# A change to a kernel

A Trainium2 kernel in raw Bass. Each change is traced through the code before it is run; then its result is given, and at the end why.

## The inputs

From the reference program:

~~~python
D_MODEL = 1024
BATCH = 1
SEQ = 512
DEPTH = 1
EPS = 1e-6
A_HEADS = 4
A_DK = 48
A_DV = 96
A_LOWRANK = 16
A_GATE_TAU = 16.0
A_CHUNK = 64
B_HEADS = 6
B_HEAD_DIM = 64
IDX_HEADS = 4
IDX_DIM = 32
B_TOPK_MAX = 256
B_QBLOCK = 32
C_HEADS = 6
C_HEAD_DIM = 64
C_PATTERNS = ((128, 1), (512, 4), (2048, 16))
C_QBLOCK = 128
D_WIDTH = 384
D_BLOCKS = 8
D_CONV = 4
D_C = 8.0
REL_BUCKETS = 32
REL_MAX_DIST = 2048
N_SOFTMAX_HEADS = B_HEADS + C_HEADS
N_BRANCH = 4
BRANCH_WIDTH = 384
MOE_GROUPS = 4
MOE_EXPERTS_PER_GROUP = 4
N_EXPERTS = MOE_GROUPS * MOE_EXPERTS_PER_GROUP
MOE_TOPK = 2
MOE_HIDDEN = 512
IN_SPLITS = (A_HEADS * A_DK, A_HEADS * A_DK, A_HEADS * A_DV, A_HEADS * A_DV, A_LOWRANK,
             B_HEADS * B_HEAD_DIM, B_HEADS * B_HEAD_DIM, B_HEADS * B_HEAD_DIM,
             IDX_HEADS * IDX_DIM, IDX_DIM, IDX_HEADS,
             C_HEADS * C_HEAD_DIM, C_HEADS * C_HEAD_DIM, C_HEADS * C_HEAD_DIM,
             D_WIDTH, D_WIDTH)
IN_TOTAL = sum(IN_SPLITS)
~~~

The reference program's inputs, by name, type and shape:

~~~text
x: float32 [1, 512, 1024]
w_in: float32 [1, 1024, 4404]
a_w2: float32 [1, 16, 192]
a_b2: float32 [1, 192]
a_gain: float32 [1, 384]
conv_w: float32 [1, 4, 384]
conv_b: float32 [1, 384]
lru_wr: float32 [1, 8, 48, 48]
lru_br: float32 [1, 384]
lru_wi: float32 [1, 8, 48, 48]
lru_bi: float32 [1, 384]
lru_lambda: float32 [1, 384]
w_gate: float32 [1, 4, 1024, 1024]
b_gate: float32 [1, 4, 1024]
w_branch: float32 [1, 4, 384, 1024]
w_out: float32 [1, 1024, 1024]
rel_bias: float32 [32, 12]
norm1: float32 [1, 1024]
norm2: float32 [1, 1024]
norm_f: float32 [1024]
moe_wrg: float32 [1, 1024, 4]
moe_brg: float32 [1, 4]
moe_wre: float32 [1, 1024, 16]
moe_bre: float32 [1, 16]
moe_wg: float32 [1, 16, 1024, 512]
moe_wu: float32 [1, 16, 1024, 512]
moe_wd: float32 [1, 16, 512, 1024]
~~~

## The kernel

This version passes the check below. Parts that the changes do not touch are left out, as marked.

~~~python
import math
from contextlib import ExitStack
import numpy as np
import concourse.bass as bass
from concourse import mybir
F32 = mybir.dt.float32
F16 = mybir.dt.float16
U32 = mybir.dt.uint32
I32 = mybir.dt.int32
ALU = mybir.AluOpType
ACT = mybir.ActivationFunctionType
AX = mybir.AxisListType
P = 128
T = 512
NT = T // P
D = 1024
KD = D // P
# ... lines 18 to 30 left out
GROUPS, EPG = 4, 4
NE = GROUPS * EPG
HID = 512
KH = HID // P
CAP = 96
# ... lines 36 to 38 left out
W16 = 1024.0
LAST = 2
# ... lines 41 to 47 stand in the diff
SKEW = 16
STEP = P // SKEW
# ... lines 50 to 62 left out
CHUNKS, CEND = [], {}
# ... lines 64 to 111 left out
STEPS = []
# ... lines 113 to 117 left out
ROUTED = NE - LAST
_at = STEPS.index(("u", ROUTED, 0))
STEPS[_at:_at + 4] = STEPS[_at + 2:_at + 4] + STEPS[_at:_at + 2]
CUT = STEPS.index(("d", NE - 1, 0))
def steps_to(kind, e):
    return STEPS.index((kind, e, 1)) + 1
def rel_bucket(dist):
    exact = BUCKETS // 2
    if dist < exact:
        return dist
# ... lines 128 to 134 stand in the diff
    sq[:, 0:P] = np.eye(P)
    r = np.arange(P)
    same = (r[:, None] // A_CHUNK) == (r[None, :] // A_CHUNK)
    sq[:, P:2 * P] = same & (r[None, :] >= r[:, None])
# ... lines 139 to 151 stand in the diff
    for j in range(n):
        dist = T - 1 - j
# ... lines 154 to 164 left out
def build(nc, d, out):
    ctx = ExitStack()
    with ctx:
        sems = {}
        def S(name):
            if name not in sems:
                sems[name] = ctx.enter_context(nc.semaphore(name))
            return sems[name]
        arena = ctx.enter_context(nc.sbuf_tensor("arena", [P, 49292], F32))
        def view(at, *shape):
            n = int(np.prod(shape))
            v = arena[:, at:at + n]
            if len(shape) == 2:
                v = v.rearrange("p (a b) -> p a b", b=shape[1])
            elif len(shape) == 3:
                v = v.rearrange("p (a b c) -> p a b c", b=shape[1], c=shape[2])
            return v
# ... lines 182 to 186 left out
        XS = 13312
        xs = view(XS, NT, D)
# ... lines 189 to 217 left out
        GR = 40076
# ... lines 219 to 233 left out
        hg = view(9216, NT, D)
# ... lines 235 to 245 left out
        EARLY, READY = 5, 10
        NS, NW = len(STAGE), len(SPLIT)
        SLOT = [*range(READY), *range(FIRST), READY, *range(FIRST, READY - 2), READY + 1]
        for _c in range(len(SLOT), len(STEPS)):
# ... lines 250 to 253 left out
            return max((i + 1 for i in range(c) if SLOT[i] == SLOT[c]), default=0)
        stage = [arena[:, STAGE[i]:STAGE[i] + CHUNK] for i in SLOT]
# ... lines 256 to 264 stand in the diff
        onehot_T = [arena[:, XS + 1536 + 256 * i:XS + 1536 + 256 * (i + 1)].bitcast(F16) for i in range(LAST)]
        yout = [arena[:, 9216 + D * i:9216 + D * (i + 1)] for i in range(2)]
        hgT = [[view(19456 + 512 * i + 256 * j, KH * CAP // 2).bitcast(F16) for j in range(2)] for i in range(2)]
        yg = [view(STAGE[SLOT[len(STEPS) - NS + t]], 2, D) for t in range(NT)]
        nf, nf_dense = arena[:, 48268:48268 + D], arena[:, 8192:8192 + D]
        y16 = [[arena[:, 9216 + D * i + 512 * j:9216 + D * i + 512 * (j + 1)].bitcast(F16) for j in range(2)] for i in range(2)]
        tok_iota = arena[:, 32768:32768 + T]
# ... lines 272 to 281 stand in the diff
        relb = sb("relb", [BUCKETS + 2, 2 * HEADS])
        NROW = 74
        rows = sb("rows", [NROW, P])
        cols = sb("cols", [P, NROW])
# ... lines 286 to 292 stand in the diff
        ones = sb("ones", [P, 1])
        eps = sb("eps", [P, 1])
        stat = sb("stat", [P, 4, NT])
        wa2 = sb("wa2", [A_RANK, 4 * 64])
        gain = sb("gain", [P, W])
        iw = sb("iw", [P, NT, IDX_HEADS])
        m8 = sb("m8", [P, 8])
        nmx = sb("nmx", [P, 4])
        lsum = sb("lsum", [P, 2, HEADS])
        rl = sb("rl", [P, 2, HEADS])
        ostat = sb("ostat", [P, NT * A_HEADS])
        wr = sb("wr", [P, KD, GROUPS + NE])
        rbias = sb("rbias", [P, GROUPS + NE])
        rt = sb("rt", [P, 16, NT, 4])
        gates = sb("gates", [P, NT, NE])
        rlog = sb("rlog", [P, NT, GROUPS + NE])
        beat = sb("beat", [P, 2, NT * (GROUPS + 1), EPG * EPG])
        beat_flat = beat[:, :, :, :].rearrange("p a b c -> p (a b c)")
# ... lines 311 to 322 stand in the diff
        sel16 = ctx.enter_context(nc.sbuf_tensor("sel16", [P, NT, NE], F16))
        selj = sb("selj", [P, 2, NT, NE])
        rank = ctx.enter_context(nc.sbuf_tensor("rank", [P, NT, NE], F16))
# ... lines 326 to 332 stand in the diff
        fits = ctx.enter_context(nc.sbuf_tensor("fits", [1, 1], I32))
        ps = [ctx.enter_context(nc.psum_tensor(f"bank{i}", [P, 512], F32)) for i in range(8)]
        main, aux, lgb = ps[0:2], ps[2:4], ps[4:6]
        oa_bank = ((ps[6], ps[7]), (ps[4], ps[5]))
# ... lines 337 to 352 stand in the diff
        def pad_columns(half_):
            return half_.rearrange("p (k a c) -> p k a c", a=2, c=64)
# ... lines 355 to 361 left out
        def split_views(c, halves):
            kind, _, _, width = CHUNKS[c]
# ... lines 364 to 378 left out
        def _(sp_):
            for t in range(NT):
                sp_.dma_start(xs[:, t, :], d["x"][0, t * P:(t + 1) * P, :]).then_inc(S(f"tokens_in{t}"), 16)
            def mixer_load(c):
                kind, name, col, width = CHUNKS[c]
                if c >= CS:
                    sp_.wait_ge(S("c_split"), c - CS + 1)
# ... lines 386 to 401 left out
            def stage_load(c):
                kind, e, hf = STEPS[c]
                k = 2 if kind == "d" else 4
                src = d["moe_w" + kind][0, e][k * P * hf:k * P * (hf + 1), :]
                src = src.rearrange("(k p) n -> p k n", k=k) if kind == "d" else src.rearrange("(p k) n -> p k n", k=k)
                sp_.dma_start(stage[c].rearrange("p (k n) -> p k n", k=k), src).then_inc(S(f"stage_landed{SLOT[c]}"), 16)
            for c in range(NC_):
                if c == CEND["early"] + 9:
                    sp_.wait_ge(S("o_done"), 2 * NT)
                    sp_.dma_start(hres, d["x"][0].rearrange("(t p) n -> p t n", p=P)).then_inc(S("xres_landed"), 16)
                    for e in range(EARLY):
                        stage_load(e)
                if CEND["cv"] + AHEAD <= c < CEND["cv"] + 2 * AHEAD:
                    i = c - CEND["cv"] - AHEAD
                    nothing = bass.AP(d["c_tab"].tensor, d["c_tab"].offset + (BUCKETS + 2) * (T + P), [(0, 2 * P), (1, D)])
                    sp_.dma_start(y_rows[2 * P * i:2 * P * (i + 1), :], nothing).then_inc(S(f"tokens_in{i}"), 16)
                mixer_load(c)
# ... lines 419 to 441 stand in the diff
                    sp_.wait_ge(S(f"y_stored{i}"), 16 * (ROUTED // 2))
                for t in range(NT):
                    sp_.wait_ge(S("split_done"), len(STEPS) - NS + t + 1)
# ... lines 445 to 455 stand in the diff
                        sp_.wait_ge(S("e_used"), e - 1)
                    s = e % 2
                    for w, name in ((wg, "moe_wg"), (wu, "moe_wu"), (wd, "moe_wd")):
                        sp_.dma_start(w[s], d[name][0, e].rearrange("(k p) n -> p k n", p=P)
                                      ).then_inc(S(f"e_landed{s}"), 16)
            for t in range(NT):
                sp_.wait_ge(S("y_done"), t + 1)
                sp_.dma_start(out[0, t * P:(t + 1) * P, :], onorm[:, t, :]).then_inc(S("stored"), 16)
            sp_.wait_ge(S("stored"), 16 * NT)
        @block.gpsimd
        def _(pool):
            pool.dma_start(cst[:, :], d["c_sq"][:, 0:NCST]).then_inc(S("cst_landed"), 16)
            pool.memset(rows[:, :], 0.0).then_inc(S("pool_step"), 1)
# ... lines 469 to 471 left out
            pool.dma_start(spread, d["c_sq"][:, NCST:]).then_inc(S("btab_landed"), 16)
            pool.memset(bd, 0.0).then_inc(S("pool_step"), 1)
            pool.memset(wa2[:, :], 0.0).then_inc(S("pool_step"), 1)
            pool.wait_ge(S("pool_step"), 3)
# ... lines 476 to 486 left out
            pool.dma_start(gain[:, :], d["a_gain"][0:1, :].to_broadcast([P, W])).then_inc(S("mixw_landed"), 16)
# ... lines 488 to 491 left out
            pool.dma_start(rbias[:, 0:GROUPS], d["moe_brg"][0:1, :].to_broadcast([P, GROUPS])).then_inc(S("wr_landed"), 16)
            pool.dma_start(rbias[:, GROUPS:], d["moe_bre"][0:1, :].to_broadcast([P, NE])).then_inc(S("wr_landed"), 16)
            pool.dma_start(cst16[:, :], d["c_half"]).then_inc(S("wr_landed"), 16)
# ... lines 495 to 499 left out
            for br in range(2):
                h0 = HEADS * (1 - br)
                for r in range(STEP):
                    toeplitz = bass.AP(scratch.tensor, scratch.offset + h0 * P * (T + P) + P - 1 - r,
                                       [(T + P - STEP, SKEW), (P * (T + P), HEADS), (1, T)])
                    pool.dma_start(bias[r:P:STEP, h0:h0 + HEADS, :], toeplitz).then_inc(S(f"bias_landed{br}"), 16)
            pool.wait_ge(S("o_done"), 2 * NT)
            pool.dma_start(gain2, d["norm2"][0:1, :].to_broadcast([P, D])).then_inc(S("gain2_landed"), 16)
# ... lines 508 to 518 stand in the diff
                        pool.dma_start(tok_iota, d["c_tab"][BUCKETS + 4:BUCKETS + 5, 0:T].to_broadcast([P, T])
# ... lines 520 to 534 stand in the diff
                        if e >= 2:
                            pool.wait_ge(S(f"y_stored{e % 2}"), 16 * (e // 2))
                        pool.indirect_dma_start(out=y_rows, out_offset=bass.IndirectOffsetOnAxis(ap=row_of[0:CAP, e:e + 1], axis=0),
# ... lines 538 to 544 stand in the diff
            def link(ins):
                state["step"] += 1
                ins.then_inc(S("act_step"), 1)
                act.wait_ge(S("act_step"), state["step"])
# ... lines 549 to 553 left out
            def csplit(c):
                kind, name, col, width = CHUNKS[c]
# ... lines 556 to 562 left out
            act.dma_start(n1rows[:, :], d["norm1"][0].rearrange("(a b) -> a b", b=P)).then_inc(S("n1_landed"), 16)
            act.wait_ge(S("memsets"), 4)
            link(act.activation(stat[:, 2, 0:1], ones[:, 0:1], ACT.Sqrt))
            def square(t):
                act.wait_ge(S(f"tokens_in{t}"), 16)
                act.activation(view(CVR + D * t, D), xs[:, t, :], ACT.Square,
                               accum_out=stat[:, 0, t:t + 1]).then_inc(S("ss_ready"), 1)
# ... lines 570 to 578 left out
            act.wait_ge(S("pool_step"), 1)
# ... lines 580 to 600 left out
            def tile_out(dst, scale=1.0, rows_=P, n=T):
# ... lines 602 to 605 left out
                kind = CHUNKS[c][0]
                drain_main(lambda b: act.activation(dst, b[0:rows_, 0:n] if kind != "R" else
# ... lines 608 to 656 left out
            for m, dst in ((0, tr), (1, ti)):
                for c in range(KW):
                    act.wait_ge(S("lru_full"), n + 1)
                    act.activation(dst[:, c, :], aux[n % 2][:, :], ACT.Tanh, scale=0.5,
                                   bias=half[:, 32 + 3 * m + c:33 + 3 * m + c]).then_inc(S("lru_tanh"), 1)
# ... lines 662 to 672 left out
            act.activation(sq_, sq_, ACT.Sqrt).then_inc(S("lru_sqrt"), 1)
# ... lines 674 to 676 left out
            act.activation(na, na, ACT.Ln, bias=ones[:, 0:1]).then_inc(S("gla_ln"), 1)
# ... lines 678 to 711 left out
            act.activation(ostat[:, :], ostat[:, :], ACT.Sqrt, scale=1.0 / A_DV, bias=eps[:, 0:1]).then_inc(S("oa_rms"), 1)
# ... lines 713 to 778 left out
            def split(c):
                act.wait_ge(S(f"stage_landed{SLOT[c]}"), landed(c))
                if c >= NW:
                    act.wait_ge(S("chunk_used"), c - NW + 1)
                act.activation(w_hi[c % NW], stage[c], ACT.Copy, scale=WSCALE).then_inc(S("hi_done"), 1)
            act.wait_ge(S("ml_done"), KD)
# ... lines 785 to 798 stand in the diff
                    act.wait_ge(S("c_split"), NC_)
                    for i in SPLIT_AT[m]:
                        split(i)
                drain_main(lambda b, m=m: act.activation(hgT_f[:, m % 2, :], b[:, :], ACT.Copy))
                if m <= KD - AHEAD and m in SPLIT_AT:
                    for i in SPLIT_AT[m]:
                        split(i)
# ... lines 806 to 813 stand in the diff
            act.activation(rt[:, 9, :, 0], rt[:, 8, :, 0], ACT.Exp).then_inc(S("rt_exp"), 1)
            def load_nf(to):
                act.dma_start(to, d["norm_f"].rearrange("(a n) -> a n", a=1).to_broadcast([P, D])).then_inc(S("nf_landed"), 16)
            def ending():
                def rms(t):
                    act.wait_ge(S("ss_ready"), NT // 2 + t + 1)
                    act.activation(stat[:, 2, t:t + 1], stat[:, 0, t:t + 1], ACT.Sqrt, scale=1.0 / D, bias=eps[:, 0:1]
                                   ).then_inc(S("rms_ready"), 1)
                for t in range(NT):
                    act.wait_ge(S("moe_done"), t + 1)
                    act.activation(onorm[:, t, :], hres[:, t, :], ACT.Square, accum_out=stat[:, 0, t:t + 1]).then_inc(S("ss_ready"), 1)
                    rms(t)
            act.wait_ge(S("path_known"), 1)
            fit = act.value_load(fits[:, :], min_val=0, max_val=1)
            with act.If(fit):
                def x_hi(e):
                    for j in range(2):
                        act.wait_ge(S("xgT_full"), 2 * e + j + 1)
# ... lines 832 to 834 left out
                                       ACT.Copy).then_inc(S("xhi_done"), 1)
# ... lines 836 to 841 stand in the diff
                            act.wait_ge(S("h_ready"), e)
                        act.activation(sgr, ps[2 * (e % 2)][:, 0:KH * CAP], ACT.Tanh, scale=0.5 / WSCALE).then_inc(S("sg_ready"), 1)
                        if e == NE - 1:
                            link(act.activation(stat[:, 2, 0:1], ones[:, 0:1], ACT.Sqrt))
                    if x_at(c):
                        x_hi(x_at(c))
                    if STEPS[c - 1][0] == "u" and STEPS[c - 1][2] and STEPS[c - 1][1] < NE - 1:
                        eh = STEPS[c - 1][1]
# ... lines 850 to 853 left out
                    if kind == "d" and hf:
                        act.wait_ge(S("chunk_used"), steps_to("d", e))
                        if e >= 2:
                            act.wait_ge(S(f"y_stored{e % 2}"), 16 * min(e // 2, ROUTED // 2))
                        for j in range(2):
                            if e < ROUTED:
                                act.activation(yout[e % 2][0:CAP, 512 * j:512 * (j + 1)], ps[4 + j][0:CAP, :], ACT.Copy,
                                               scale=1.0 / (WSCALE * HSCALE)).then_inc(S("y_out"), 1)
                            else:
# ... lines 863 to 876 stand in the diff
                n = 0
# ... lines 878 to 886 left out
        def _(pe):
# ... lines 888 to 937 left out
            pe.transpose(ps[7][:, 3 * P:3 * P + KD], n1rows[:, :], ident[0:KD, 0:KD]).then_inc(S("small_T"), 1)
# ... lines 939 to 1167 left out
            for m in range(KD + 2):
                if m < KD:
# ... lines 1170 to 1172 left out
                    last.then_inc(S("out_full"), 1)
                if 1 <= m <= KD:
                    pe.wait_ge(S("hg_ready"), m)
                    b = main_bank()
                    for t in range(NT):
                        last = pe.transpose(b[:, t * P:(t + 1) * P], hg[:, t, (m - 1) * P:m * P], ident)
                    main_full(last)
                if m >= 2:
# ... lines 1181 to 1184 left out
                                         start=(k == 0 and t == 0), stop=(k == KD - 1), skip_group_check=True)
                    last.then_inc(S("hgT_used"), 1)
# ... lines 1187 to 1196 stand in the diff
                for t in range(NT):
                    last = pe.matmul(near_token(e), onehot_near[e][:, t, :], told[:, t, 0:1, e],
                                     start=(t == 0), stop=(t == NT - 1))
                last.then_inc(S("token_full"), 1)
            pe.wait_ge(S("path_known"), 1)
            fit = pe.value_load(fits[:, :], min_val=0, max_val=1)
            with pe.If(fit):
                def all_tokens():
# ... lines 1205 to 1222 stand in the diff
                    pe.matmul(ps[2][:, :], w_hi[0][:, 0:P], w_hi[0][:, 0:512], start=True, stop=True)
                x_transposes(0)
                for c, (kind, e, hf) in enumerate(STEPS):
                    if kind == "d" and not hf:
# ... lines 1227 to 1232 left out
                        else:
                            pe.wait_ge(S("token_read"), NEAR + 1)
                    if kind == "g":
                        pe.wait_ge(S("xlo_done"), 2 * e + hf + 1)
                        if e >= 2 and not hf:
                            pe.wait_ge(S("h_ready"), e - 1)
                    if c >= CUT:
                        pe.wait_ge(S(f"stage_landed{SLOT[c]}"), landed(c))
# ... lines 1241 to 1248 left out
                    pe.wait_ge(S("split_done"), c + 1)
# ... lines 1250 to 1278 left out
                pe.wait_ge(S("onehot_ready"), NEAR + NT + 1 + LAST)
# ... lines 1280 to 1283 left out
                for t in range(NT):
                    if t == NT - 1:
# ... lines 1286 to 1292 stand in the diff
                        last = pe.transpose(b[:, t * P:(t + 1) * P], xs[:, t, c * P:(c + 1) * P], ident)
                    main_full(last)
                pe.wait_ge(S("main_empty"), MEND["x2T"])
                n = y = 0
                for e in range(NE):
# ... lines 1298 to 1310 left out
                    if e == 0:
                        pe.wait_ge(S("token_read"), NEAR)
# ... lines 1313 to 1323 left out
        def _(dve):
            state = {"chain": "dve_step", "step": 0, "sig": {}, "chunk": 0, "main_hi": 0, "bank": MEND["ag"]}
            def link(ins):
                state["step"] += 1
                ins.then_inc(S(state["chain"]), 1)
                dve.wait_ge(S(state["chain"]), state["step"])
            def new_chain(name, sig):
                state.update(chain=name, step=0, sig=dict(sig))
            def sig(name, ins):
                n = state["sig"][name] = state["sig"].get(name, 0) + 1
                ins.then_inc(S(name), 1)
                dve.wait_ge(S(name), n)
            def tell(name, ins):
                state["sig"][name] = state["sig"].get(name, 0) + 1
                ins.then_inc(S(name), 1)
            ts, tt, stt = dve.tensor_scalar, dve.tensor_tensor, dve.scalar_tensor_tensor
            def flat(v):
                s = v.shape
                if len(s) == 3:
                    return v.rearrange("p a b -> p (a b)")
                return v
            dve.memset(ones[:, :], 1.0).then_inc(S("memsets"), 1)
# ... lines 1346 to 1617 left out
            for n, (m, b_) in enumerate(TERMS):
# ... lines 1619 to 1635 left out
                if b_ == (2 if early else 0):
                    sig("merge_done", stt(merged[:, m, :], g_, 1.0, aux[n % 2][:, :], ALU.add, ALU.mult))
                else:
                    link(stt(gterm, g_, 1.0, aux[n % 2][:, :], ALU.add, ALU.mult))
                    sig("merge_done", tt(merged[:, m, :], merged[:, m, :], gterm, ALU.add))
                if early and b_ % 2:
                    advance(PAIR0[m, b_ - 1] + AHEAD + 1)
            merged_lo(KD - 1)
            dve.wait_ge(S("xres_landed"), 16)
            def split(c):
                dve.wait_ge(S("hi_done"), c + 1)
                tell("split_done", stt(w_lo[c % NW], stage[c], WSCALE, w_hi[c % NW], ALU.mult, ALU.subtract))
            dve.wait_ge(S("gain2_landed"), 32)
            for m in range(KD):
                advance(CEND["merge"] + m + AHEAD)
                for i in SPLIT_AT.get(m - 1, ()):
                    split(i)
                dve.wait_ge(S("out_full"), m + 1)
                h_ = hres[:, :, m * P:(m + 1) * P]
                sig("h_done", stt(h_, lgb[m % 2][:, :].rearrange("p (t c) -> p t c", c=P), 1.0 / WSCALE, h_, ALU.mult, ALU.add))
                tell("hg_ready", tt(hg[:, :, m * P:(m + 1) * P], h_,
                                   gain2[:, m * P:(m + 1) * P].unsqueeze(1).to_broadcast([P, NT, P]), ALU.mult))
            dve.wait_ge(S("ssq_ready"), NT * KD)
# ... lines 1659 to 1664 stand in the diff
            wide = [P, NT * (GROUPS + 1), EPG, EPG]
            other, own = v.unsqueeze(2).to_broadcast(wide), v.unsqueeze(3).to_broadcast(wide)
            ahead, lead = (beat[:, j, :, :].rearrange("p n (i j) -> p n i j", j=EPG) for j in range(2))
            link(tt(rlog[:, :, :], ps[6][:, 0:NT * nr].rearrange("p (t n) -> p t n", n=nr),
                    stat[:, 3, :].unsqueeze(2).to_broadcast([P, NT, nr]), ALU.mult))
            link(tt(rlog[:, :, :], rlog[:, :, :], rbias[:, :].unsqueeze(1).to_broadcast([P, NT, nr]), ALU.add))
# ... lines 1671 to 1680 stand in the diff
            def R1(i, j=0):
                return rt[:, i, :, j:j + 1]
# ... lines 1683 to 1706 stand in the diff
                link(dve.tensor_reduce(R1(11), R(2), axis=AX.X, op=ALU.add))
                link(dve.reciprocal(R1(11), R1(11)))
                link(ts(R1(12), R1(9), 1.0, None, ALU.add))
# ... lines 1710 to 1726 left out
            with dve.If(fit):
                new_chain("dve_step_body", before)
                def x_lo(e):
                    for j in range(2):
                        dve.wait_ge(S("xhi_done"), 2 * e + j + 1)
                        hi, lo = (v[:, 4 * j:4 * j + 4, :].rearrange("p a b -> p (a b)") for v in xgT[e % 2])
                        tell("xlo_done", tt(lo, ps[6 + j][:, 0:4 * CAP], hi, ALU.subtract))
# ... lines 1734 to 1746 left out
                def tell_lists():
                    weights()
                    link(dve.tensor_copy(told[:, :, 1, :], selj[:, 1, :, :]))
                    for j, w in enumerate((w1, w2)):
                        link(tt(selj[:, j, :, :], selj[:, j, :, :], w.to_broadcast([P, NT, NE]), ALU.mult))
                    link(tt(gates[:, :, :], selj[:, 0, :, :], selj[:, 1, :, :], ALU.add))
                    link(ts(gates[:, :, :], gates[:, :, :], W16, None, ALU.mult))
                    link(dve.tensor_copy(told[:, :, 2, :], gates[:, :, :]))
                    tell("onehot_ready", tt(told[:, :, 3, :], gates[:, :, :], told[:, :, 2, :], ALU.subtract))
                def all_slots():
                    dve.wait_ge(S("token_full"), NEAR + 1)
                    got = ps[4][0:CAP, 0:4 * NE].rearrange("p (e a) -> p a e", a=4)
                    link(dve.tensor_copy(slotw[0:CAP, :], got[:, 2, ROUTED:]))
# ... lines 1760 to 1774 stand in the diff
                        dve.wait_ge(S("chunk_used"), steps_to("u", e))
                        b0 = 2 * (e % 2)
                        link(stt(sgr, sgr, 1.0, ps[b0][:, 0:KH * CAP], ALU.add, ALU.mult))
                        tell("h_ready", stt(hid, sgr, 0.5 * HSCALE / WSCALE ** 2, ps[b0 + 1][:, 0:KH * CAP],
                                            ALU.mult, ALU.mult))
                    if STEPS[c - 1][0] == "u" and STEPS[c - 1][2] and STEPS[c - 1][1] < NE - 1:
# ... lines 1781 to 1794 stand in the diff
                def add_last(t):
# ... lines 1796 to 1829 left out
def kernel(**inputs):
# ... lines 1831 to 1840 left out
    d["x2_rows"] = nc.dram_tensor("x2_rows", (T, D), F32, kind="Internal").ap()
# ... lines 1842 to 1846 left out
~~~

## The check

Each version is built for the chip and then run in the instruction-level simulator with its race detector on. The run must end, and the outputs must be finite and agree with the reference within bounds. A version can fail by a data race, a semaphore race, a deadlock, NaN or inf, wrong values, a read of memory that it has not written, or a refusal by the build. The simulator fills memory that was never written with NaN and refuses most reads of bytes that still belong to an earlier tile.

## Change 1, to the kernel above

~~~diff
--- before.py
+++ after.py
@@ -41,7 +41,8 @@
 AHEAD = 4
 FIRST = 5
 LOOK = 5
-WARM = 12
+WARM = 6
+PRE = 1
 NEAR = 2
 SPLIT_AT = {1: (0,), 2: (1,), 3: (2,), 5: (3, 4)}
 NOWHERE = 2 * T
@@ -128,7 +129,7 @@
     big = exact + int(np.float32(np.log(np.float32(dist) / np.float32(exact)) / np.float32(math.log(MAX_DIST / exact))
                                  * np.float32(BUCKETS - exact)))
     return min(big, BUCKETS - 1)
-NCST = 3 * P + 20
+NCST = 3 * P + 40
 PACKED = {"pack": (("alr", A_RANK), ("iw", IDX_HEADS)), "ikpack": (("ik", IDX_DIM),)}
 def constants():
     sq = np.zeros((P, NCST + P), np.float32)
@@ -139,13 +140,15 @@
     sq[:, 2 * P:3 * P] = np.where(r[None, :] > r[:, None], BIG, 0.0)
     sq[:, 3 * P:3 * P + 4] = r[:, None] + P * np.arange(NT)[None, :]
     sq[:, 3 * P + 4:3 * P + 20] = np.where(np.tril(np.ones((EPG, EPG)), -1), 0.0, np.finfo(np.float32).tiny).reshape(-1)
+    sq[:, 3 * P + 20:3 * P + 40] = np.repeat([0.5, 1.5], [EPG, NE])
     for h in range(IDX_HEADS):
         for n in range(IDX_DIM):
             sq[n % 16 + 64 * (n // 16), NCST + IDX_DIM * h + n] = 1.0
-    half = np.zeros((P, 2 * P), np.float16)
-    half[:, 0:P] = r[:, None] < r[None, :]
+    half = np.zeros((P, 2 * P + CAP), np.float16)
+    half[:, 0:P] = (r[:, None] < r[None, :]) - float(NOWHERE) * np.eye(P)
     half[:, P:2 * P] = 1.0
-    numbers = np.repeat(np.arange(1, P + 1, dtype=np.float16), NE)[None, :]
+    half[:, 2 * P:] = np.arange(CAP) - NOWHERE
+    numbers = (np.repeat(np.arange(P), NE) - NOWHERE).astype(np.float16)[None, :]
     n = T + P
     tab = np.zeros((BUCKETS + 5, n), np.float32)
     tab[BUCKETS + 4, 0:T] = np.arange(T)
@@ -256,9 +259,9 @@
         w_hi = [arena[:, a:a + CHUNK // 2].bitcast(F16) for a, _ in SPLIT]
         w_lo = [arena[:, a:a + CHUNK // 2].bitcast(F16) for _, a in SPLIT]
         gain2 = arena[:, 48268:48268 + D]
-        onehot = view(9216, NT, CAP * (NE - NEAR) // 2).bitcast(F16).rearrange("p t (c e) -> p t c e", e=NE - NEAR)
+        onehot = view(9216, NT, P * NE // 2).bitcast(F16).rearrange("p t (c e) -> p t c e", e=NE)
         slots = view(19456, P * NE // 2).bitcast(F16).rearrange("p (c e) -> p c e", e=NE)
-        xg = arena[:, 8192:8192 + D]
+        xg = [arena[:, 8192:8192 + D], arena[:, 6144:6144 + D]]
         def token_half(v):
             return v.bitcast(F16).rearrange("p (k c) -> p k c", c=CAP)
         sgr, hid = view(XS + 768, KH * CAP), view(XS + 1152, KH * CAP)
@@ -272,10 +275,10 @@
         def sb(name, shape):
             return ctx.enter_context(nc.sbuf_tensor(name, shape, F32))
         cst = sb("cst", [P, NCST])
-        tokid, beaten_by = cst[:, 3 * P:3 * P + 4], cst[:, 3 * P + 4:3 * P + 20]
+        tokid, beaten_by, place_below = cst[:, 3 * P:3 * P + 4], cst[:, 3 * P + 4:3 * P + 20], cst[:, 3 * P + 20:3 * P + 40]
         spread = view(OT[3], P)
-        cst16 = ctx.enter_context(nc.sbuf_tensor("cst16", [P, 2 * P], F16))
-        earlier, allones = cst16[:, 0:P], cst16[:, P:2 * P]
+        cst16 = ctx.enter_context(nc.sbuf_tensor("cst16", [P, 2 * P + CAP], F16))
+        earlier, allones, places16 = cst16[:, 0:P], cst16[:, P:2 * P], cst16[:, 2 * P:]
         ident, glamask, future = cst[:, 0:P], cst[:, P:2 * P], cst[:, 2 * P:3 * P]
         btab = arena[0:BUCKETS + 2, CVR + 4608:CVR + 4608 + T + P]
         bias_rows = arena[0:2 * HEADS, CVR + 5248:CVR + 5248 + T + P]
@@ -286,7 +289,7 @@
         c_norm1, c_norm2, c_bgate = cols[:, 0:8], cols[:, 8:16], cols[:, 16:48]
         c_convw, c_convb, c_br, c_bi, c_lam, c_b2 = (cols[:, 48:60], cols[:, 60:63], cols[:, 63:66], cols[:, 66:69],
                                                      cols[:, 69:72], cols[:, 72:74])
-        n1rows = sb("n1rows", [KD, P])
+        n1rows = arena[0:KD, GR + 6144:GR + 6144 + P]
         n1cols = sb("n1cols", [P, KD])
         half = sb("half", [P, 38])
         sp = sb("sp", [P, 8, 3])
@@ -311,12 +314,18 @@
         xgT = [[token_half(view(XS + 384 * j, KD * CAP // 2)) for j in range(2)],
                [token_half(beat_flat[:, 0:KD * CAP // 2]), token_half(view(39436, KD * CAP // 2))]]
         onehot_near = [v.rearrange("p (t c) -> p t c", t=NT) for v in
-                       (beat_flat[:, KD * CAP // 2:(KD + NT) * CAP // 2].bitcast(F16), view(39820, NT * CAP // 2).bitcast(F16))]
+                       (beat_flat[:, KD * CAP // 2:KD * CAP // 2 + NT * P // 2].bitcast(F16), view(39820, NT * P // 2).bitcast(F16))]
         def x_at(c):
             kind, e, hf = STEPS[c]
-            if e + 1 < NE and hf and kind == ("u" if e < NEAR else "g"):
+            if c == 0:
+                return 1
+            if c == STEPS.index(("d", 0, 0)):
+                return 2
+            if NEAR <= e < NE - 1 and hf and kind == "g":
                 return e + 1
             return None
+        def x_gathered(e):
+            return xg[1] if e == 1 else xg[0]
         place = sb("place", [P, 3, NT, GROUPS + 1, EPG])
         etop = sb("etop", [P, 2, NT, NE])
         ssq = sb("ssq", [P, NT, KD])
@@ -326,7 +335,7 @@
         total = sb("total", [P, 2])
         wsel = sb("wsel", [P, 2, NT])
         told = ctx.enter_context(nc.sbuf_tensor("told", [P, NT, 4, NE], F16))
-        slotv = sb("slotv", [P, 3, NE])
+        slotv = sb("slotv", [P, 2, NE])
         slotw = sb("slotw", [P, LAST])
         row_of = ctx.enter_context(nc.sbuf_tensor("row_of", [P, NE], U32))
         token_of = ctx.enter_context(nc.sbuf_tensor("token_of", [P, NE], U32))
@@ -337,16 +346,16 @@
         sum_bank = ((ps[2], ps[3]), (ps[6], ps[7]), (ps[4], ps[5]), (ps[0], ps[1]))
         scratch, x2_rows, y_rows = d["bias_scratch"], d["x2_rows"], d["y_rows"]
         def near_token(e):
-            return ps[7][0:CAP, e:e + 1]
+            return ps[7][:, e:e + 1]
         def y_bank(e):
             return ps[0:2] if e == NE - 1 else ps[4:6]
         MIXW = 20 + 1 + 1
         block = ctx.enter_context(nc.Block())
         def onehot_views(t):
-            return (onehot[:, t, :, :], slots[:, 0:CAP, NEAR:], rank[:, t, NEAR:].unsqueeze(1).to_broadcast([P, CAP, NE - NEAR]))
+            return (onehot[:, t, 0:CAP, :], slots[:, 0:CAP, :], rank[:, t, :].unsqueeze(1).to_broadcast([P, CAP, NE]))
         def near_views(e):
-            return (onehot_near[e], slots[:, 0:CAP, e].unsqueeze(1).to_broadcast([P, NT, CAP]),
-                    rank[:, :, e].unsqueeze(2).to_broadcast([P, NT, CAP]))
+            return (onehot_near[e][:, :, 0:CAP], places16.unsqueeze(1).to_broadcast([P, NT, CAP]),
+                    ps[5][:, 0:NT * NE].rearrange("p (t e) -> p t e", e=NE)[:, :, e].unsqueeze(2).to_broadcast([P, NT, CAP]))
         def landed_count(c):
             return 16 * sum({"branch": 2, "pack": 3, "ikpack": 2}.get(CHUNKS[j][0], 1) for j in range(c % CS, c + 1, CS))
         PACK0 = KD * 2 * A_DK
@@ -419,23 +428,28 @@
             sp_.wait_ge(S("merge_done"), 4 * KD)
             for c in range(EARLY, READY - 2):
                 stage_load(c)
-            for c in range(READY, READY + FIRST - 1):
+            for c in range(READY, READY + FIRST):
                 sp_.wait_ge(S("split_done"), splits_ahead(c))
                 stage_load(c)
-            for t in range(NT):
-                sp_.wait_ge(S("x2_ready"), t + 1)
+            for t in (NT - 1, *range(NT - 1)):
+                if t == NT - 1:
+                    sp_.wait_ge(S("rstd2_ready"), 2)
+                else:
+                    sp_.wait_ge(S("x2_ready"), t + 1)
                 sp_.dma_start(x2_rows[t * P:(t + 1) * P, :], xs[:, t, :]).then_inc(S("x2_stored"), 16)
+            sp_.wait_ge(S("xg_landed"), 16)
+            stage_load(READY - 2)
             sp_.wait_ge(S("path_known"), 1)
             fit = sp_.value_load(fits[:, :], min_val=0, max_val=1)
             with sp_.If(fit):
-                sp_.wait_ge(S("xg_landed"), 16)
-                sp_.wait_ge(S("out_full"), KD)
-                for c in (READY - 2, READY - 1, *range(READY + FIRST - 1, len(STEPS))):
+                sp_.wait_ge(S("x2_stored"), 16 * NT)
+                stage_load(READY + FIRST)
+                sp_.wait_ge(S("xgT_full"), 4)
+                stage_load(READY - 1)
+                for c in range(READY + FIRST + 1, len(STEPS)):
                     if splits_ahead(c):
                         sp_.wait_ge(S("split_done"), splits_ahead(c))
-                    elif c == READY + FIRST:
-                        sp_.wait_ge(S("x2_stored"), 16 * NT)
-                    elif c > READY:
+                    else:
                         sp_.wait_ge(S("token_full"), NEAR + 1)
                     stage_load(c)
                 for i in range(2):
@@ -445,11 +459,9 @@
                     sp_.dma_start(yg[t], y_rows.rearrange("(j t p) n -> t p j n", j=2, p=P)[t]
                                   ).then_inc(S(f"tokens_in{t}"), 16)
             with sp_.Else():
-                for i in range(READY):
-                    if i < READY - 2:
-                        sp_.wait_ge(S(f"stage_landed{i}"), 32 if i < FIRST - 1 else 16)
-                sp_.wait_ge(S("out_full"), KD)
-                sp_.wait_ge(S("split_done"), FIRST)
+                for i in range(READY - 1):
+                    sp_.wait_ge(S(f"stage_landed{i}"), 32 if i < FIRST else 16)
+                sp_.wait_ge(S("split_done"), FIRST + PRE)
                 sp_.wait_ge(S("token_full"), NEAR)
                 for e in range(NE):
                     if e >= 2:
@@ -508,11 +520,22 @@
             pool.wait_ge(S("merge_done"), NBR * EARLY_M)
             pool.dma_start(slots.rearrange("p c e -> p (c e)"), d["c_slots"].to_broadcast([P, P * NE])).then_inc(S("gain2_landed"), 16)
             pool.wait_ge(S("out_full"), KD)
-            pool.memset(xg, 0.0).then_inc(S("xg_clear"), 1)
+            for v in xg:
+                pool.memset(v, 0.0).then_inc(S("pool_step"), 1)
+            pool.wait_ge(S("pool_step"), 5)
+            def gather_rows(e):
+                pool.indirect_dma_start(out=x_gathered(e)[0:CAP, :], out_offset=None, in_=x2_rows,
+                                        in_offset=bass.IndirectOffsetOnAxis(ap=token_of[0:CAP, e:e + 1], axis=0),
+                                        bounds_check=T - 1, oob_is_err=False).then_inc(S("xg1_landed" if e == 1 else "xg_landed"), 16)
+            pool.wait_ge(S("token_read"), 1)
+            pool.wait_ge(S("x2_stored"), 16 * NT)
+            gather_rows(0)
+            pool.wait_ge(S("token_read"), 2)
+            gather_rows(1)
             pool.wait_ge(S("path_known"), 1)
             fit = pool.value_load(fits[:, :], min_val=0, max_val=1)
             with pool.If(fit):
-                for n in range(ROUTED + 3):
+                for n in range(NEAR, ROUTED + 3):
                     if n == 4:
                         for t in range(NT):
                             pool.wait_ge(S(f"tokens_in{t}"), 32)
@@ -520,15 +543,10 @@
                                        ).then_inc(S("gain2_landed"), 16)
                     if n < NE:
                         e = n
-                        if e == 0:
-                            pool.wait_ge(S("xg_clear"), 1)
-                            pool.wait_ge(S("x2_stored"), 16 * NT)
-                        else:
-                            pool.wait_ge(S("xgT_full"), 2 * e)
-                        pool.wait_ge(S("token_read"), min(e, NEAR) + 1)
-                        pool.indirect_dma_start(out=xg[0:CAP, :], out_offset=None, in_=x2_rows,
-                                                in_offset=bass.IndirectOffsetOnAxis(ap=token_of[0:CAP, e:e + 1], axis=0),
-                                                bounds_check=T - 1, oob_is_err=False).then_inc(S("xg_landed"), 16)
+                        pool.wait_ge(S("xgT_full"), 2 * e)
+                        if e == NEAR:
+                            pool.wait_ge(S("token_read"), NEAR + 1)
+                        gather_rows(e)
                     if n >= 3:
                         e = n - 3
                         pool.wait_ge(S("y_out"), 2 * (e + 1))
@@ -538,7 +556,7 @@
                                                 in_=yout[e % 2][0:CAP, :], in_offset=None, bounds_check=2 * T - 1, oob_is_err=False
                                                 ).then_inc(S(f"y_stored{e % 2}"), 16)
             with pool.Else():
-                pool.wait_ge(S("x2_stored"), 16 * NT)
+                pool.wait_ge(S("xg_landed"), 16)
         @block.scalar
         def _(act):
             state = {"main": 0, "step": 0, "chunk": 0}
@@ -785,14 +803,14 @@
             for m in range(KD):
                 if CEND["merge"] + AHEAD + m < NC_:
                     csplit(CEND["merge"] + AHEAD + m)
-                if m == KD - 1:
-                    link(act.activation(stat[:, 2, 0:1], ones[:, 0:1], ACT.Sqrt))
                 act.wait_ge(S("h_done"), m + 1)
                 if m:
                     act.wait_ge(S("ssq_ready"), NT * m)
                 for t in range(NT):
                     act.activation(sq_dump[:, t, :], hres[:, t, m * P:(m + 1) * P], ACT.Square, accum_out=ssq[:, t, m:m + 1]
                                    ).then_inc(S("ssq_ready"), 1)
+                if m == KD - 2:
+                    link(act.activation(stat[:, 2, 0:1], ones[:, 0:1], ACT.Sqrt))
                 if m >= 2:
                     act.wait_ge(S("hgT_used"), m - 1)
                 if m > KD - AHEAD and m in SPLIT_AT:
@@ -806,8 +824,11 @@
             act.wait_ge(S("ms_ready"), 1)
             act.activation(stat[:, 2, :], stat[:, 0, :], ACT.Sqrt, scale=1.0 / D, bias=eps[:, 0:1]).then_inc(S("rms_ready"), 1)
             act.wait_ge(S("rstd2_ready"), 1)
-            for t in range(NT):
+            for t in range(NT - 1):
                 act.activation(xs[:, t, :], hg[:, t, :], ACT.Copy, scale=stat[:, 3, t:t + 1]).then_inc(S("x2_ready"), 1)
+            act.wait_ge(S("hgT_used"), KD)
+            for i in range(FIRST, FIRST + PRE):
+                split(i)
             act.wait_ge(S("rt_sub"), 1)
             act.activation(rt[:, 2, :, :], rt[:, 1, :, :], ACT.Exp).then_inc(S("rt_exp"), 1)
             act.wait_ge(S("rt_diff"), 1)
@@ -836,6 +857,8 @@
                 x_hi(0)
                 act.wait_ge(S("hgT_used"), KD)
                 for c, (kind, e, hf) in enumerate(STEPS):
+                    if FIRST + PRE <= c + LOOK < CUT:
+                        split(c + LOOK)
                     if kind == "g" and hf:
                         act.wait_ge(S("chunk_used"), steps_to("g", e))
                         if e >= 1:
@@ -863,14 +886,13 @@
                                 act.wait_ge(S("token_read"), NEAR + 1)
                                 act.activation(y16[e % 2][0][0:CAP, 512 * j:512 * (j + 1)], y_bank(e)[j][0:CAP, :], ACT.Copy,
                                                scale=slotw[0:CAP, e - ROUTED:e - ROUTED + 1]).then_inc(S("y_out"), 1)
-                    if FIRST <= c + LOOK < CUT:
-                        split(c + LOOK)
                     if c == len(STEPS) // 2:
                         load_nf(nf)
                 ending()
             with act.Else():
-                act.wait_ge(S("xg_clear"), 1)
-                act.wait_ge(S("onehot_ready"), NEAR + NT)
+                act.wait_ge(S("xg_landed"), 16)
+                act.wait_ge(S("xg1_landed"), 16)
+                act.wait_ge(S("onehot_ready"), NEAR)
                 load_nf(nf_dense)
                 for c in range(KD):
                     drain_main(lambda b, c=c: act.activation(xnT[:, c, :], b[:, :], ACT.Copy))
@@ -1187,10 +1209,11 @@
             pe.wait_ge(S("sel_ready"), 1)
             for t in range(NT):
                 for t2 in range(t + 1):
-                    pe.matmul(ps[5][:, t * NE:(t + 1) * NE], earlier if t2 == t else allones, sel16[:, t2, :],
-                              start=(t2 == 0), stop=(t2 == t))
+                    last = pe.matmul(ps[5][:, t * NE:(t + 1) * NE], earlier if t2 == t else allones, sel16[:, t2, :],
+                                     start=(t2 == 0), stop=(t2 == t))
+            last.then_inc(S("rank_full"), 1)
             for t in range(NT):
-                last = pe.matmul(ps[5][:, NT * NE:(NT + 1) * NE], allones, sel16[:, t, :], start=(t == 0), stop=(t == NT - 1))
+                last = pe.matmul(ps[6][:, 0:NE], allones, sel16[:, t, :], start=(t == 0), stop=(t == NT - 1))
             last.then_inc(S("rank_full"), 1)
             for e in range(NEAR):
                 pe.wait_ge(S("onehot_ready"), e + 1)
@@ -1205,18 +1228,21 @@
                     pe.wait_ge(S("onehot_ready"), NEAR + NT + 1)
                     for e in range(NE):
                         for t in range(NT):
-                            last = pe.matmul(ps[4][0:CAP, 4 * e:4 * e + 4], onehot_near[e][:, t, :] if e < NEAR else onehot[:, t, :, e - NEAR],
+                            last = pe.matmul(ps[4][:, 4 * e:4 * e + 4], onehot[:, t, :, e],
                                              told[:, t, :, e], start=(t == 0), stop=(t == NT - 1))
                     last.then_inc(S("token_full"), 1)
                 def x_transposes(e):
-                    pe.wait_ge(S("xg_landed"), 16 * (e + 1))
+                    if e == 1:
+                        pe.wait_ge(S("xg1_landed"), 16)
+                    else:
+                        pe.wait_ge(S("xg_landed"), 16 * max(e, 1))
                     if e == 0:
                         pe.wait_ge(S("token_read"), NEAR)
                     else:
                         pe.wait_ge(S("xlo_done"), 2 * e)
                     for j in range(2):
                         for k in range(4):
-                            last = pe.transpose(ps[6 + j][:, k * CAP:(k + 1) * CAP], xg[0:CAP, 4 * P * j + k:4 * P * (j + 1):4],
+                            last = pe.transpose(ps[6 + j][:, k * CAP:(k + 1) * CAP], x_gathered(e)[0:CAP, 4 * P * j + k:4 * P * (j + 1):4],
                                                 ident[0:CAP, 0:CAP])
                         last.then_inc(S("xgT_full"), 1)
                 for _ in range(WARM):
@@ -1286,7 +1312,8 @@
                         put_back(t, 0)
                     put_back(t, 1).then_inc(S("sum_full"), 1)
             with pe.Else():
-                pe.wait_ge(S("x2_ready"), NT)
+                pe.wait_ge(S("x2_ready"), NT - 1)
+                pe.wait_ge(S("rstd2_ready"), 2)
                 for c in range(KD):
                     b = main_bank()
                     for t in range(NT):
@@ -1659,6 +1686,7 @@
             sig("ms_ready", dve.tensor_reduce(stat[:, 0, :], ssq[:, :, :], axis=AX.X, op=ALU.add))
             dve.wait_ge(S("rms_ready"), 3)
             sig("rstd2_ready", dve.reciprocal(stat[:, 3, :], stat[:, 2, :]))
+            tell("rstd2_ready", ts(xs[:, NT - 1, :], hg[:, NT - 1, :], stat[:, 3, NT - 1:NT], None, ALU.mult))
             dve.wait_ge(S("hgT_used"), KD)
             nr = GROUPS + NE
             v = rlog[:, :, :].rearrange("p t (g e) -> p (t g) e", e=EPG)
@@ -1671,10 +1699,10 @@
             link(tt(lead, other, own, ALU.subtract))
             link(tt(ahead, lead, beaten_by.rearrange("p (i j) -> p i j", j=EPG).unsqueeze(1).to_broadcast(wide), ALU.is_ge))
             link(dve.tensor_reduce(place[:, 0, :, :, :].rearrange("p t g e -> p (t g) e"), ahead, axis=AX.X, op=ALU.add))
-            link(ts(place[:, 1, :, :, :], place[:, 0, :, :, :], 0.5, None, ALU.is_lt))
-            link(ts(place[:, 2, :, :, :], place[:, 0, :, :, :], 1.5, None, ALU.is_lt))
+            link(tt(place[:, 1, :, :, :].rearrange("p t g e -> p t (g e)"), place[:, 0, :, :, :].rearrange("p t g e -> p t (g e)"),
+                    place_below.unsqueeze(1).to_broadcast([P, NT, GROUPS + NE]), ALU.is_lt))
             group = place[:, 1, :, 0, :].unsqueeze(3).to_broadcast([P, NT, GROUPS, EPG])
-            sig("sel_ready", tt(sel16[:, :, :].rearrange("p t (g e) -> p t g e", e=EPG), place[:, 2, :, 1:, :], group, ALU.mult))
+            sig("sel_ready", tt(sel16[:, :, :].rearrange("p t (g e) -> p t g e", e=EPG), place[:, 1, :, 1:, :], group, ALU.mult))
             gl, elog = rlog[:, :, 0:GROUPS], rlog[:, :, GROUPS:]
             def R(i):
                 return rt[:, i, :, :]
@@ -1683,24 +1711,26 @@
             link(dve.tensor_reduce(R1(0), gl, axis=AX.X, op=ALU.max))
             sig("rt_sub", tt(R(1), gl, R1(0).to_broadcast([P, NT, GROUPS]), ALU.subtract))
             dve.wait_ge(S("rank_full"), 1)
-            link(stt(flat(rank[:, :, :]), ps[5][:, 0:NT * NE], 1.0, flat(sel16[:, :, :]), ALU.add, ALU.mult))
             sig("onehot_ready", tt(*near_views(0), ALU.is_equal))
-            link(dve.tensor_reduce(total[:, 0:1], ps[5][:, NT * NE:(NT + 1) * NE], axis=AX.X, op=ALU.max))
-            sig("path_known", ts(fits[:, :], total[0:1, 0:1], float(CAP), None, ALU.is_le))
+            dve.wait_ge(S("rank_full"), 2)
+            link(dve.tensor_reduce(total[:, 0:1], ps[6][:, 0:NE], axis=AX.X, op=ALU.max))
+            sig("path_known", ts(fits[:, :], total[0:1, 0:1], -1.0, None, ALU.is_le))
             for e in range(NEAR):
                 dve.wait_ge(S("token_full"), e + 1)
-                sig("token_read", ts(token_of[0:CAP, e:e + 1], near_token(e), float(NOWHERE), None, ALU.add))
+                sig("token_read", ts(token_of[0:CAP, e:e + 1], near_token(e)[0:CAP, :], float(NOWHERE), None, ALU.add))
                 if e + 1 < NEAR:
-                    tell("onehot_ready", tt(*near_views(e + 1), ALU.is_equal))
-            link(tt(selj[:, 0, :, :].rearrange("p t (g e) -> p t g e", e=EPG), place[:, 1, :, 1:, :], group, ALU.mult))
+                    sig("onehot_ready", tt(*near_views(e + 1), ALU.is_equal))
+            for i in range(FIRST, FIRST + PRE):
+                split(i)
+            link(dve.tensor_copy(flat(rank[:, :, :]), ps[5][:, 0:NT * NE]))
+            link(ts(place[:, 2, :, :, :], place[:, 0, :, :, :], 0.5, None, ALU.is_lt))
+            link(tt(selj[:, 0, :, :].rearrange("p t (g e) -> p t g e", e=EPG), place[:, 2, :, 1:, :], group, ALU.mult))
             link(tt(selj[:, 1, :, :], sel16[:, :, :], selj[:, 0, :, :], ALU.subtract))
             for j in range(2):
                 link(tt(etop[:, j, :, :], elog, selj[:, j, :, :], ALU.mult))
                 link(dve.tensor_reduce(R1(7, j), etop[:, j, :, :], axis=AX.X, op=ALU.add))
             sig("rt_diff", tt(R1(8), R1(7, 1), R1(7, 0), ALU.subtract))
-            dve.wait_ge(S("x2_ready"), NT)
-            for t in range(NT):
-                tell("onehot_ready", tt(*onehot_views(t), ALU.is_equal))
+            dve.wait_ge(S("x2_ready"), NT - 1)
             w1, w2 = wsel[:, 0, :].unsqueeze(2), wsel[:, 1, :].unsqueeze(2)
             def weights():
                 dve.wait_ge(S("rt_exp"), 2)
@@ -1760,15 +1790,23 @@
                     link(tt(slotw[0:CAP, :], slotw[0:CAP, :], got[:, 3, ROUTED:], ALU.add))
                     link(ts(slotw[0:CAP, :], slotw[0:CAP, :], 1.0 / (HSCALE * W16), None, ALU.mult))
                     link(ts(slotw[0:CAP, 0:LAST - 1], slotw[0:CAP, 0:LAST - 1], 1.0 / WSCALE, None, ALU.mult))
-                    link(ts(slotv[0:CAP, 1, :], got[:, 0, :], float(NOWHERE), None, ALU.add))
-                    link(dve.tensor_copy(token_of[0:CAP, NEAR:], slotv[0:CAP, 1, NEAR:]))
-                    link(stt(slotv[0:CAP, 2, :], got[:, 1, :], float(T), slotv[0:CAP, 1, :], ALU.mult, ALU.add))
-                    sig("token_read", dve.tensor_copy(row_of[0:CAP, :], slotv[0:CAP, 2, :]))
+                    link(ts(slotv[0:CAP, 0, :], got[:, 0, :], float(NOWHERE), None, ALU.add))
+                    link(dve.tensor_copy(token_of[0:CAP, NEAR:], slotv[0:CAP, 0, NEAR:]))
+                    link(stt(slotv[0:CAP, 1, :], got[:, 1, :], float(T), slotv[0:CAP, 0, :], ALU.mult, ALU.add))
+                    sig("token_read", dve.tensor_copy(row_of[0:CAP, :], slotv[0:CAP, 1, :]))
                 x_lo(0)
                 for c, (kind, e, hf) in enumerate(STEPS):
-                    if c == 4:
+                    if c == 0:
+                        for t in range(NT):
+                            tell("onehot_ready", tt(*onehot_views(t), ALU.is_equal))
+                        x_lo(1)
+                    if c == 3:
                         all_slots()
-                    if x_at(c):
+                    if FIRST + PRE <= c + LOOK < CUT:
+                        split(c + LOOK)
+                    if c == 1:
+                        tell_lists()
+                    if c and x_at(c):
                         x_lo(x_at(c))
                     if kind == "u" and hf:
                         dve.wait_ge(S("sg_ready"), e + 1)
@@ -1781,14 +1819,10 @@
                         h_lo(STEPS[c - 1][1])
                     if kind == "d" and hf and e >= ROUTED:
                         y_lo(e)
-                    if FIRST <= c + LOOK < CUT:
-                        split(c + LOOK)
-                    if c == 1:
-                        tell_lists()
                     if c == 4 * NE // 2:
                         dve.wait_ge(S("gain2_landed"), 48)
                         for i in range(LAST):
-                            tell("onehot_ready", ts(onehot_T[i][0:CAP, :], tok_iota[0:CAP, :], slotv[0:CAP, 1, ROUTED + i:ROUTED + i + 1], None, ALU.is_equal))
+                            tell("onehot_ready", ts(onehot_T[i][0:CAP, :], tok_iota[0:CAP, :], slotv[0:CAP, 0, ROUTED + i:ROUTED + i + 1], None, ALU.is_equal))
                     if c >= len(STEPS) - NT:
                         for t in ((0,), (), (1,), (2, 3))[c - len(STEPS) + NT]:
                             add_rows(t)
~~~

### Trace

1. Hunks in order.
 - Constants: WARM 12 to 6, new PRE = 1, NCST + 20 (place thresholds), `earlier` gets -1024 on its diagonal, `places16`, slot numbers now starting at -1024.
 - Layout: `onehot` 128 wide for 16 experts, `xg` becomes two buffers (8192 and 6144), `n1rows` moves into the arena, `onehot_near` gets 128-wide rows, `slotv` shrinks.
 - SP: loads chunk 14 and chunk 8 before the branch, stores tile 3 of x2 first, changed Else waits.
 - Pool: two memsets, gathers 0 and 1 before the branch.
 - ACT: Sqrt preload moved, tile 3 of `xs` dropped, split(5) before the branch, Else waits.
 - PE: `rank_full` raised twice, totals to `ps[6]`, 128-column selectors, `xg1_landed`.
 - DVE: writes tile 3 of `xs`, one compare for `place`, `path_known` tests -1.0, later rank copy and one-hots.

2. Space. `cst` adds 80 bytes and `cst16` 192; `slotv` gives back 64 and `n1rows` 512. The total falls. `onehot` is 4 x 1024 words, 9216 to 13312, which is exactly XS. `onehot_near[0]` is words 384 to 640 of `beat`, whose size is 2*20*16 = 640. `onehot_near[1]` is 39820 to 40076, which is GR. All fit to the word.

3. Numbers. A selected token's rank is (earlier count) - 1024; an unselected one's is at least 0. Places run from -1024 to -929, exact in fp16, so unselected tokens never match. `near_views` has one SBUF input and one PSUM input, and the Trainium skill allows VectorE one PSUM tensor input. `place_below` is 0.5 for 4 columns and 1.5 for 16, matching (g e) = 20. `group` then holds the top group and the other rows the top two. `selj` takes `place[:, 2]`, which holds `place[:, 0] < 0.5`, written and linked just before. The values agree with the old ones.

4. Which path runs? Totals use `allones`, still 1.0, so `ps[6][:, 0:NE]` holds counts, all at least 0. `ts(fits[:, :], total[0:1, 0:1], -1.0, None, ALU.is_le)` therefore gives 0 always. Every engine takes Else, the dense path. That path is a full computation, so the test forces the fallback and does not stub out the result. The If bodies must still build but do not run.

5. Bank order on the common part. `ps[6]` held the router logits; DVE read them into `rlog` before `sel_ready`, which PE awaits before writing totals. DVE reads `ps[5]` after `rank_full` 1, when all rank matmuls are done, while PE is on banks 6 and 7. DVE reads `ps[6]` after `rank_full` 2. For `ps[7]`: PE's e = 1 matmuls await `onehot_ready` 2, issued after `token_read` 1. No two engines share a bank here.

6. The rank copy from `ps[5]` now comes after `path_known`. Can PE's Else overwrite bank 5 first? PE must pass `pe.wait_ge(S("main_empty"), MEND["x2T"])`, and ACT drains those banks only in its Else. ACT gets there after its second Exp, hence after `rt_diff`, which DVE signals after the linked rank copy. That chain closes the question.

7. Stage counts. SLOT maps chunks 0 to 9 to slots 0 to 9 and chunks 10 to 14 to slots 0 to 4. Loads before the branch are 0 to 7, 10 to 14 and 8. Slots 0 to 4 reach 32 and 5 to 8 reach 16, exactly what `for i in range(READY - 1)` awaits. Chunk 14 needs `split_done` 5, reached at DVE's m = 6. No count is out of reach.

8. split(5) before the branch. Slot 5 is loaded after `merge_done`. ACT runs it after x2 and `hgT_used` KD; DVE follows on `hi_done` 6, before `rt_diff`. If NW were 5, `act.wait_ge(S("chunk_used"), c - NW + 1)` would need a chunk used before the branch, which could not come. The SPLIT list is left out, so this stays open; with six buffers no wait arises.

9. x2. DVE's `sig` gives `rstd2_ready` 1 and its `tell` gives 2. ACT awaits 1; SP and PE await 2. ACT gives `x2_ready` 3, matching NT - 1 on SP, PE and DVE. SP stores tiles 3, 0, 1, 2; Pool awaits 64 before gathering. `pool_step` 5 follows the three printed memsets plus two; omitted Pool lines could only be checked if printed.

10. Buffers in Else. The removed `out_full` wait on SP is covered: Pool awaits it before the memsets and gathers, and SP awaits `xg_landed`, which also follows `x2_stored`. Gather 1 writes 6144 to 7168, and SP does not await `xg1_landed` before loading dense weights. Do those overlap? Their addresses are not printed. ACT, which writes `xnT` and `nf_dense`, awaits both gathers. The one-hots of `onehot_views` are now written only in If, so ACT's smaller `onehot_ready` wait of 2 covers the last near one-hot.

11. Stale columns. `near_views` writes `onehot_near[e][:, :, 0:CAP]`, but PE loads `onehot_near[e][:, t, :]`, all 128 columns. Columns 96 to 127 hold old bytes: for e = 0, fp32 differences from `beat` seen as fp16, some possibly NaN patterns. Where do they go? A stationary column feeds only its own output partition, so the garbage stays in `ps[7]` partitions 96 to 127, and the reader takes `near_token(e)[0:CAP, :]`. For e = 0 the bytes were written. For e = 1, words 40012 to 40076 lie beyond the old buffer; whether earlier phases wrote them is not printed. The outputs cannot be reached; a check of intermediate values or unwritten bytes could object.

12. `n1rows` at 46220 is read by an early PE transpose; the other early users of that region are left out.

13. Weighing. No printed line gives a certain failure. The forced fallback should produce right values, and its moved waits are covered through `xg_landed`, `rt_diff` and `main_empty`. The riskiest new access is the 128-column load of `onehot_near`, contained by the `[0:CAP, :]` slice of the reader; next come split(5) with an unseen NW and gather 1 beside the dense loads. The forecast is a pass, with NaN on the way as the chief alternative.

Verdict before the run: it passes the check (chance of passing: 63 in 100).

### Result

The version produced NaN or inf.

~~~text
NonfiniteError: beat has 44 nan elements, 0.2685546875%
~~~

## Trying a fix

Step 11 found it: 44 NaNs at 0.2685546875% means 16384 elements, one 128 by 128 fp16 operand of `onehot_near[0]` in `beat`. `onehot_views` has the same slip: `onehot[:, t, :, e]` is read 128 wide. Widening both writes cures it and keeps the wide loads.

~~~diff
--- before.py
+++ after.py
@@ -145,8 +145,8 @@
         for n in range(IDX_DIM):
             sq[n % 16 + 64 * (n // 16), NCST + IDX_DIM * h + n] = 1.0
-    half = np.zeros((P, 2 * P + CAP), np.float16)
+    half = np.zeros((P, 3 * P), np.float16)
     half[:, 0:P] = (r[:, None] < r[None, :]) - float(NOWHERE) * np.eye(P)
     half[:, P:2 * P] = 1.0
-    half[:, 2 * P:] = np.arange(CAP) - NOWHERE
+    half[:, 2 * P:] = np.arange(P) - NOWHERE
     numbers = (np.repeat(np.arange(P), NE) - NOWHERE).astype(np.float16)[None, :]
     n = T + P
@@ -278,5 +278,5 @@
         tokid, beaten_by, place_below = cst[:, 3 * P:3 * P + 4], cst[:, 3 * P + 4:3 * P + 20], cst[:, 3 * P + 20:3 * P + 40]
         spread = view(OT[3], P)
-        cst16 = ctx.enter_context(nc.sbuf_tensor("cst16", [P, 2 * P + CAP], F16))
+        cst16 = ctx.enter_context(nc.sbuf_tensor("cst16", [P, 3 * P], F16))
         earlier, allones, places16 = cst16[:, 0:P], cst16[:, P:2 * P], cst16[:, 2 * P:]
         ident, glamask, future = cst[:, 0:P], cst[:, P:2 * P], cst[:, 2 * P:3 * P]
@@ -353,8 +353,8 @@
         block = ctx.enter_context(nc.Block())
         def onehot_views(t):
-            return (onehot[:, t, 0:CAP, :], slots[:, 0:CAP, :], rank[:, t, :].unsqueeze(1).to_broadcast([P, CAP, NE]))
+            return (onehot[:, t, :, :], slots[:, :, :], rank[:, t, :].unsqueeze(1).to_broadcast([P, P, NE]))
         def near_views(e):
-            return (onehot_near[e][:, :, 0:CAP], places16.unsqueeze(1).to_broadcast([P, NT, CAP]),
-                    ps[5][:, 0:NT * NE].rearrange("p (t e) -> p t e", e=NE)[:, :, e].unsqueeze(2).to_broadcast([P, NT, CAP]))
+            return (onehot_near[e], places16.unsqueeze(1).to_broadcast([P, NT, P]),
+                    ps[5][:, 0:NT * NE].rearrange("p (t e) -> p t e", e=NE)[:, :, e].unsqueeze(2).to_broadcast([P, NT, P]))
         def landed_count(c):
             return 16 * sum({"branch": 2, "pack": 3, "ikpack": 2}.get(CHUNKS[j][0], 1) for j in range(c % CS, c + 1, CS))
~~~

Every column that PE loads is now a fresh 0 or 1, written before the same `onehot_ready` count. The extra places are exact in fp16 and feed only partitions 96 to 127, which no reader takes. `cst16` grows by 64 bytes per partition, less than the change freed. The shape of `c_half` likely follows `constants()`. A fault hidden behind the NaN, such as gather 1 beside the dense weight loads or the moved `n1rows`, is the main remaining risk. Chance of passing: 82 in 100.

The patched version passed the check.

The run confirms the cure at `onehot_near`: its compares now fill all 128 columns, where the change wrote CAP of them, and no wait is added. The 128-wide load is kept. The values that DVE reads from `ps[7]` are the same with and without the patch, which only gives the unused columns finite bytes. The same widening in `onehot_views` mends a like place but is not proven, because `fits` is always 0 and the If body that reads `onehot` does not run. The patched version was not run on a chip.

## Why change 1 failed

The result shows the deciding rule: the simulator refuses NaN in a matmul operand, even where no reader takes the product of those columns. Before the change the rows were CAP wide and every column that PE loaded had been written.

This is a fault of the check only, by the Trainium skill's TensorE page: a matmul computes `lhsT.T @ rhs`, so the extra columns reach only partitions 96 to 127 of `ps[7]`, and DVE reads `near_token(e)[0:CAP, :]`.

The trace in hindsight. The forecast before the first run was wrong. Step 11 found the place and the bytes, then set "The outputs cannot be reached" beside "a check of intermediate values or unwritten bytes could object" and did not decide between them. Step 13 took the load as "contained" by the reader's slice and put "NaN on the way" second, although the check as stated fails a version by NaN and does not limit that to the outputs.

The chance could be estimated: a random half-word is an fp16 NaN in about 3% of cases, and one load reads 128 x 16 low halves, so dozens of NaNs were to be expected.

Step 11's range for e = 1 does lie beyond the old buffer, but it is not the set of stale words. Each `t` takes 64 words and leaves the last 16, so the stale words are 39868 to 39884, 39932 to 39948, 39996 to 40012 and 40060 to 40076. Words 40012 to 40060 are written by `t` = 3. In the patched version `near_views` writes all of these words. The counts of steps 2, 3, 4 and 7 hold.

To carry over. When a change widens a matmul's stationary operand beyond the columns its producer writes, check what bytes the extra columns hold in the operand's dtype: old fp32 data read as fp16 can be NaN, and the simulator objects at the read even if the affected output partitions are never used.
